# Transformer block: convolution, latent attention, feed-forward, gated projection and final norm

A Trainium2 kernel in Tile, and a series of changes to it. Each change is traced through the code, then its result is given.

The kernel keeps activations transposed, channels on the 128 partitions and 1024 positions along the free dimension, and splits each fp32 operand of `gemm` into a high and a low float32r part so that `gemm` sums three products in PSUM. It runs the latent projections and the convolution branch, then eight attention heads in 64 query blocks, then the feed-forward groups, the gated projection and a final norm. Weights rotate through the `wraw`, `whi` and `wlo` slots of `wp`, scratch rotates through four `tmp` slots, and PSUM gives two `big` and four `small` slots. The tensor engine follows the code's order because of `manual_schedule`, while the other engines are ordered by tracked dependences and by slots. `tick` counts an estimated clock, and `defer` places the norm work between the matmuls of later units.

## The inputs

The reference program's inputs, by name, type and shape:

~~~text
x: float32 [1, 1024, 1024]
p: float32 [1, 1, 1024, 256]
norm_mix_g: float32 [1, 1024]
w_in: float32 [1, 1024, 1952]
conv_w: float32 [1, 3, 512]
q_norm_g: float32 [1, 256]
w_uq: float32 [1, 256, 768]
kv_norm_g: float32 [1, 128]
w_ukv: float32 [1, 128, 1024]
w_o: float32 [1, 1024, 1024]
norm_ffn_g: float32 [1, 1024]
w_up: float32 [1, 1024, 5632]
ffn_conv_w: float32 [1, 3, 5632]
ffn_conv_b: float32 [1, 5632]
w_down: float32 [1, 2816, 1024]
ple_norm_g: float32 [1, 1024]
w_ple_gate: float32 [1, 1024, 1024]
w_ple_proj: float32 [1, 256, 1024]
final_norm_g: float32 [1024]
~~~

## The kernel

This version passes the check below.

~~~python
from contextlib import ExitStack
import concourse.bass as bass
import concourse.tile as tile
from concourse import mybir
from concourse._compat import with_exitstack
F32 = mybir.dt.float32
FR = mybir.dt.float32r
I32 = mybir.dt.int32
AF = mybir.ActivationFunctionType
ALU = mybir.AluOpType
AX = mybir.AxisListType
P = 128
S = 1024
D = 1024
H = 8
NC_ = D // P
NFF = 22
EPS = 1e-6
SCALE = 96.0 ** -0.5
GROUPS = [4, 4, 4, 4, 3, 3]
V_MIX, V_FFN, V_PLE, V_FIN, V_Q, V_KV, V_CW, V_FW, V_FB = 0, 8, 16, 24, 32, 34, 35, 47, 179
NV = 223
U_CONV, U_OC, U_OM, U_UP, U_GATE, U_PROJ = 0, 12, 16, 20, 64, 72
@with_exitstack
def tile_block(ctx, tc, xT, pT, wlat, wun, wdn, wuq, wukv, vecs, cst, out):
    nc = tc.nc
    mm = nc.tensor.matmul
    act = nc.scalar.activation
    tt = nc.vector.tensor_tensor
    ptt = nc.gpsimd.tensor_tensor
    stt = nc.vector.scalar_tensor_tensor
    ctx.enter_context(tc.manual_schedule(engines={mybir.EngineType.PE}))
    def pool(name, side, bufs=1):
        st = ExitStack()
        p = st.enter_context(tc.tile_pool(name=name, bufs=bufs, side=side, reuse_waits="tile"))
        return p, st.close
    const, const_done = pool("const", "left")
    wp, wp_done = pool("wp", "left", 2)
    tmp, tmp_done = pool("tmp", "left", 4)
    ps = ctx.enter_context(tc.tile_pool(name="ps", bufs=2, space=bass.MemoryType.PSUM))
    dram = ctx.enter_context(tc.tile_pool(name="dram", bufs=1, space=bass.MemoryType.DRAM))
    f = lambda t: t.bitcast(F32)
    HALF = [slice(0, 512), slice(512, 1024)]
    tpool = [tmp]
    def ft(dt=F32, shape=None):
        return tpool[0].tile(shape or [P, S], dt, name="tmp")
    def big():
        return ps.tile([P, S], F32, name="big")
    def small():
        return ps.tile([P, 512], F32, name="small", bufs=4)
    def halves(p):
        return [p[:, s] for s in HALF]
    def pieces(acc):
        if isinstance(acc, list):
            return [(acc[i], HALF[i]) for i in range(2)]
        return [(acc, slice(0, S))]
    clock = [0.0]
    later = []
    def defer(us, fn):
        later.append((clock[0] + us, len(later), fn))
    def tick(us):
        clock[0] += us
        while True:
            due = [x for x in later if x[0] <= clock[0]]
            if not due:
                return
            x = min(due)
            later.remove(x)
            x[2]()
    def flush():
        while later:
            x = min(later)
            later.remove(x)
            x[2]()
    vec = const.tile([P, NV], F32, name="vec")
    nc.scalar.dma_start(out=vec, in_=vecs)
    ident = const.tile([P, P], F32, name="ident")
    ones = const.tile([P, 1], F32, name="ones")
    nc.vector.memset(ones, 1.0)
    eps = const.tile([P, 1], F32, name="eps")
    nc.vector.memset(eps, EPS)
    onesr = const.tile([P, P], FR, name="onesr")
    nc.vector.memset(f(onesr), 1.0)
    def vc(i):
        return vec[:, i:i + 1]
    def load_raw(src, n=1024, eng=None):
        raw = wp.tile([P, n], F32, name="wraw", bufs=3)
        (eng or nc.sync).dma_start(out=raw, in_=src)
        return raw
    def load_unit(src, n=1024):
        raw = load_raw(src, n)
        wh = wp.tile([P, n], FR, name="whi")
        wl = wp.tile([P, n], FR, name="wlo")
        act(out=wh, in_=raw, func=AF.Copy)
        ptt(out=wl, in0=raw, in1=f(wh), op=ALU.subtract)
        return wh, wl
    def gemm(acc, wh, wl, xh, xl, first, last, sl=HALF):
        hv = acc if isinstance(acc, list) else halves(acc)
        for p, s in zip(hv, sl):
            mm(p, wh, xh[:, s], start=first, stop=False)
        for p, s in zip(hv, sl):
            mm(p, wh, xl[:, s], start=False, stop=False)
        for p, s in zip(hv, sl):
            mm(p, wl, xh[:, s], start=False, stop=last)
        tick(0.00127 * sum(x.stop - x.start for x in sl))
    def blocks(acc, w, base, xh, xl, ks, n):
        for k in ks:
            c = slice((base + k) * P, (base + k) * P + P)
            gemm(acc, w[0][:, c], w[1][:, c], xh[k], xl[k], k == 0, k == n - 1)
    def unit_gemm(u, xh, xl, acc=None):
        w = load_unit(wun[u])
        acc = acc or big()
        blocks(acc, w, 0, xh, xl, range(8), 8)
        return acc
    def rsqrt(y, v, t):
        ts = nc.vector.tensor_scalar
        yi = y.bitcast(I32)
        ts(out=yi, in0=v.bitcast(I32), scalar1=1, scalar2=None, op0=ALU.logical_shift_right)
        ts(out=yi, in0=yi, scalar1=-1.0, scalar2=float(0x5F3759DF), op0=ALU.mult, op1=ALU.add)
        for _ in range(3):
            act(out=t, in_=y, func=AF.Square)
            stt(out=t, in0=t, scalar=-0.5, in1=v, op0=ALU.mult, op1=ALU.mult)
            stt(out=y, in0=t, scalar=1.5, in1=y, op0=ALU.add, op1=ALU.mult)
    def rbc(ss, dim, r, wait, then, gap=0.5, sh=None, sl=None):
        n = ss.shape[1]
        sh = sh or ft(FR)[:, 0:n]
        sl = sl or ft(FR)[:, 0:n]
        nc.vector.tensor_copy(out=sh, in_=ss)
        tt(out=sl, in0=ss, in1=f(sh), op=ALU.subtract)
        q = ft()[:, 0:n]
        parts = [slice(c, min(c + 512, n)) for c in range(0, n, 512)]
        def part(i):
            s = parts[i]
            p = small()[:, 0:s.stop - s.start]
            mm(p, onesr, sh[:, s], start=True, stop=False)
            mm(p, onesr, sl[:, s], start=False, stop=True)
            act(out=ss[:, s], in_=p, func=AF.Identity, scale=1.0 / dim, bias=eps)
            rsqrt(r[:, s], ss[:, s], q[:, s])
            if i + 1 < len(parts):
                defer(gap, lambda: part(i + 1))
            else:
                then(r)
        defer(wait, lambda: part(0))
    def rbc_last(ss, dim, then):
        n = ss.shape[1] // P
        p8 = small()
        for t in range(n):
            mm(p8[:, t:t + 1], ss[:, t * P:t * P + P], ones, start=True, stop=True)
        v, y, t = [const.tile([P, n], F32, name=m) for m in ("rv", "ry", "rt")]
        nc.vector.tensor_scalar(out=v, in0=p8[:, 0:n], scalar1=1.0 / dim, scalar2=EPS, op0=ALU.mult, op1=ALU.add)
        act(out=t, in_=v, func=AF.Sqrt)
        nc.vector.reciprocal(out=y, in_=t)
        stt(out=t, in0=y, scalar=-0.5, in1=y, op0=ALU.mult, op1=ALU.mult)
        tt(out=t, in0=t, in1=v, op=ALU.mult)
        stt(out=y, in0=t, scalar=1.5, in1=y, op0=ALU.add, op1=ALU.mult)
        p = small()[:, 0:n * P]
        for t in range(n):
            mm(p[:, t * P:t * P + P], y[:, t:t + 1].to_broadcast([P, P]), ident, start=True, stop=True)
        then(p)
    def conv3(src, w, bias):
        t = ft()
        if bias is None:
            act(out=t, in_=src, func=AF.Copy, scale=vc(w + 1))
        else:
            act(out=t, in_=src, func=AF.Identity, scale=vc(w + 1), bias=vc(bias))
        stt(out=t[:, 1:S], in0=src[:, 0:S - 1], scalar=vc(w), in1=t[:, 1:S], op0=ALU.mult, op1=ALU.add)
        stt(out=t[:, 0:S - 1], in0=src[:, 1:S], scalar=vc(w + 2), in1=t[:, 0:S - 1], op0=ALU.mult, op1=ALU.add)
        return t
    def split(src, hi, lo, eng=None):
        nc.scalar.copy(out=hi, in_=src)
        (eng or nc.gpsimd).tensor_tensor(out=lo, in0=src, in1=f(hi), op=ALU.subtract)
    def split_gain(x, g, hi, lo):
        act(out=hi, in_=x, func=AF.Copy, scale=g)
        stt(out=lo, in0=x, scalar=g, in1=f(hi), op0=ALU.mult, op1=ALU.subtract)
    def square_acc(ss, x, first, eng=None):
        if first:
            act(out=ss, in_=x, func=AF.Square)
        else:
            q = ft()[:, 0:x.shape[1]]
            act(out=q, in_=x, func=AF.Square)
            (eng or nc.gpsimd).tensor_tensor(out=ss, in0=ss, in1=q, op=ALU.add)
    def times(out_, acc, b):
        for p, s in pieces(acc):
            tt(out=out_[:, s], in0=p, in1=b[:, s], op=ALU.mult)
    latp, lat_done = pool("latp", "left")
    hp, h_done = pool("hp", "right")
    rawp, raw_done = pool("rawp", "right")
    qh = [latp.tile([P, S], FR, name=f"qh{i}") for i in range(2)]
    ql = [latp.tile([P, S], FR, name=f"ql{i}") for i in range(2)]
    kvh = latp.tile([P, S], FR, name="kvh")
    kvl = latp.tile([P, S], FR, name="kvl")
    T = latp.tile([P, S], F32, name="ropet")
    kth = [latp.tile([P, S], FR, name=f"kth{i}") for i in range(3)]
    ktl = [latp.tile([P, S], FR, name=f"ktl{i}") for i in range(3)]
    hh = [hp.tile([P, S], FR, name=f"hh{c}") for c in range(NC_)]
    hl = [hp.tile([P, S], FR, name=f"hl{c}") for c in range(NC_)]
    ss = rawp.tile([P, S], F32, name="ss")
    pq = [big(), big()]
    pkv = [small(), small()]
    pkr = [small(), small()]
    for c in range(NC_):
        raw = load_raw(wlat[c], 448)
        x = ft()
        if c == 0:
            for s in HALF:
                nc.sync.dma_start(out=x[:, s], in_=xT[c][:, s])
        else:
            nc.sync.dma_start(out=x, in_=xT[c])
        if c == 1:
            nc.sync.dma_start(out=ident, in_=cst[:, S:S + P])
        wh = wp.tile([P, 512], FR, name="whi")
        wl = wp.tile([P, 384], FR, name="wlo")
        nc.vector.tensor_copy(out=wh[:, 0:384], in_=raw[:, 0:384])
        nc.vector.tensor_copy(out=wh[:, 448:512], in_=raw[:, 384:448])
        for s in (HALF if c == 0 else [slice(0, S)]):
            split_gain(x[:, s], vc(V_MIX + c), hh[c][:, s], hl[c][:, s])
        tt(out=wl, in0=raw[:, 0:384], in1=f(wh)[:, 0:384], op=ALU.subtract)
        tt(out=wh[:, 384:448], in0=raw[:, 384:448], in1=f(wh)[:, 448:512], op=ALU.subtract)
        square_acc(ss, x, c == 0)
        a, z = c == 0, c == NC_ - 1
        gemm(pq[0], wh[:, 0:128], wl[:, 0:128], hh[c], hl[c], a, z)
        gemm(pq[1], wh[:, 128:256], wl[:, 128:256], hh[c], hl[c], a, z)
        gemm(pkv, wh[:, 256:384], wl[:, 256:384], hh[c], hl[c], a, z)
        for h in range(2):
            mm(pkr[h], wh[:, 384:512], hh[c][:, HALF[h]], start=a, stop=False)
        for h in range(2):
            mm(pkr[h], wh[:, 384:512], hl[c][:, HALF[h]], start=False, stop=z)
        tick(0.87)
    nc.sync.dma_start(out=T, in_=cst[:, 0:S])
    rawq = [rawp.tile([P, S], F32, name=f"rawq{i}") for i in range(2)]
    rawkv = rawp.tile([P, S], F32, name="rawkv")
    rawkr = rawp.tile([P, S], F32, name="rawkr")
    nc.vector.tensor_copy(out=rawq[0], in_=pq[0])
    nc.scalar.copy(out=rawq[1], in_=pq[1])
    krt = ft()
    for h in range(2):
        s = HALF[h]
        nc.scalar.copy(out=rawkv[:, s], in_=pkv[h])
        nc.scalar.copy(out=krt[64:128, s], in_=pkr[h][0:64])
        tt(out=rawkr[64:128, s], in0=pkr[h][64:128], in1=krt[64:128, s], op=ALU.add)
    def lat_norm(rows, dim, g, his, los):
        for i, t in enumerate(rows):
            square_acc(ss, t, i == 0)
        def then(r):
            for i, t in enumerate(rows):
                stt(out=t, in0=t, scalar=vc(g + i), in1=r, op0=ALU.mult, op1=ALU.mult)
                split(t, his[i], los[i])
        r = rawp.tile([P, S], F32, name="rbc")
        defer(14.0, lambda: rbc(ss, dim, r, 6.0, then, sh=kth[1], sl=kth[2]))
    r1 = [None]
    def lat_q():
        for t in rawq:
            ptt(out=t, in0=t, in1=r1[0], op=ALU.mult)
        lat_norm(rawq, 256, V_Q, qh, ql)
    def lat_kv():
        ptt(out=rawkv, in0=rawkv, in1=r1[0], op=ALU.mult)
        lat_norm([rawkv], 128, V_KV, [kvh], [kvl])
    def k_split(b, r, c, src):
        act(out=kth[b][r, c], in_=src, func=AF.Copy, scale=SCALE)
        stt(out=ktl[b][r, c], in0=src, scalar=SCALE, in1=f(kth[b])[r, c], op0=ALU.mult, op1=ALU.subtract)
    def lat_kr():
        tt(out=rawkr[64:128], in0=rawkr[64:128], in1=r1[0][64:128], op=ALU.mult)
        tt(out=rawkr[64:128], in0=rawkr[64:128], in1=T[64:128], op=ALU.mult)
        sw = ft()
        nc.scalar.copy(out=sw[64:96], in_=rawkr[96:128])
        nc.scalar.copy(out=sw[96:128], in_=rawkr[64:96])
        tt(out=sw[64:128], in0=sw[64:128], in1=rawkr[64:128], op=ALU.add)
        k_split(0, slice(64, 128), slice(0, S), sw[64:128])
        for i in range(1, 3):
            nc.vector.tensor_copy(out=kth[i][64:128], in_=f(kth[0])[64:128])
            nc.vector.tensor_copy(out=ktl[i][64:128], in_=f(ktl[0])[64:128])
    def set_r1(r):
        r1[0] = r
        defer(10, lat_q)
        defer(42, lat_kv)
        defer(80, lat_kr)
    rbc(ss, D, hp.tile([P, S], F32, name="rbc"), 6.0, set_r1)
    ycp, yc_done = pool("ycp", "left")
    yh, yl = [], []
    for b in range(4):
        pc = unit_gemm(U_CONV + 3 * b, hh, hl)
        t0 = ft()
        times(t0, pc, r1[0])
        pg = unit_gemm(U_CONV + 3 * b + 1, hh, hl)
        ptt(out=t0, in0=t0, in1=r1[0], op=ALU.mult)
        tt(out=t0, in0=pg, in1=t0, op=ALU.mult)
        t1 = conv3(t0, V_CW + 3 * b, None)
        ptt(out=t1, in0=t1, in1=r1[0], op=ALU.mult)
        pb = unit_gemm(U_CONV + 3 * b + 2, hh, hl)
        tt(out=t1, in0=pb, in1=t1, op=ALU.mult)
        a = ycp.tile([P, S], FR, name=f"ych{b}")
        z = ycp.tile([P, S], FR, name=f"ycl{b}")
        split(t1, a, z)
        yh.append(a)
        yl.append(z)
    flush()
    raw_done()
    h_done()
    yp, y_done = pool("yp", "right")
    atp, at_done = pool("atp", "right")
    YH = [yp.tile([P, S], FR, name=f"ymh{i}") for i in range(4)]
    YL = [yp.tile([P, S], FR, name=f"yml{i}") for i in range(4)]
    V = [atp.tile([P, H, P], FR, name=f"v{k}") for k in range(8)]
    kwh = atp.tile([P, 512], FR, name="kwh")
    kwl = atp.tile([P, 512], FR, name="kwl")
    raw = load_raw(wukv)
    vwh = atp.tile([P, 512], FR, name="vwh")
    vwl = atp.tile([P, 512], FR, name="vwl")
    nc.scalar.copy(out=vwh, in_=raw[:, 512:1024])
    ptt(out=vwl, in0=raw[:, 512:1024], in1=f(vwh), op=ALU.subtract)
    nc.scalar.copy(out=kwh, in_=raw[:, 0:512])
    ptt(out=kwl, in0=raw[:, 0:512], in1=f(kwh), op=ALU.subtract)
    def v_chunk(k):
        c = slice(k * P, k * P + P)
        p = small()
        mm(p, kvh[:, c], vwh, start=True, stop=False)
        mm(p, kvh[:, c], vwl, start=False, stop=False)
        mm(p, kvl[:, c], vwh, start=False, stop=True)
        p3 = p.rearrange("p (h v) -> p h v", v=64)
        nc.scalar.copy(out=V[k][:, :, 0:64], in_=p3)
        tt(out=V[k][:, :, 64:128], in0=p3, in1=f(V[k])[:, :, 0:64], op=ALU.subtract)
        tick(0.65)
    def k_pair(h, n):
        p = small()
        c = slice(h * 64, h * 64 + P)
        gemm([p], kwh[:, c], kwl[:, c], kvh, kvl, True, True, [HALF[n]])
        for i in range(2):
            k_split((h + i) % 3, slice(0, 64), HALF[n], p[i * 64:i * 64 + 64])
    uq = [None]
    def q_head(h, n):
        if h % 2 == 0 and n == 0:
            uq[0] = load_unit(wuq[h // 2], 512)
        if n == 0:
            qT[h] = [atp.tile([P, S], FR, name=m, bufs=2) for m in ("qth", "qtl")]
        p = small()
        s = HALF[n]
        wh, wl = uq[0]
        for k in range(2):
            c = slice(k * 256 + (h % 2) * P, k * 256 + (h % 2) * P + P)
            gemm([p], wh[:, c], wl[:, c], qh[k], ql[k], k == 0, k == 1, [s])
        q = ft()[:, 0:512]
        tt(out=q, in0=p, in1=T[:, s], op=ALU.mult)
        split(q, qT[h][0][:, s], qT[h][1][:, s])
    qT = {}
    x1d = dram.tile([NC_, P, S], F32, name="x1d")
    oc = {}
    ow = {}
    def out_conv(d, ks):
        if d % 2 == 0 and ks[0] == 0:
            ow[d // 2] = load_unit(wun[U_OC + d // 2])
        if d not in oc:
            oc[d] = [small(), small()] if d == 7 else big()
        blocks(oc[d], ow[d // 2], d % 2 * 4, yh, yl, ks, 4)
        if ks[-1] == 3:
            x = ft()
            nc.sync.dma_start(out=x, in_=xT[d])
            for p, s in pieces(oc[d]):
                tt(out=x[:, s], in0=p, in1=x[:, s], op=ALU.add)
            nc.sync.dma_start(out=x1d[d], in_=x)
    NT = 8 * H
    E_ = {}
    PT = {}
    def scores(i):
        h = i // 8
        c = slice(i % 8 * P, i % 8 * P + P)
        qa, qz = qT[h]
        ka, kz = kth[h % 3], ktl[h % 3]
        p = big()
        for s in HALF:
            mm(p[:, s], qa[:, c], ka[:, s], start=True, stop=False)
        for s in HALF:
            mm(p[:, s], qa[:, c], kz[:, s], start=False, stop=False)
        for s in HALF:
            mm(p[:, s], qz[:, c], ka[:, s], start=False, stop=True)
        m = const.tile([P, 1], F32, name="mx", bufs=4)
        su = const.tile([P, 1], F32, name="sm", bufs=4)
        nc.vector.tensor_reduce(m, p, AX.X, ALU.max, negate=True)
        e = ft()
        act(out=e, in_=p, func=AF.Exp, bias=m, accum_out=su)
        nc.vector.reciprocal(out=su, in_=su)
        if i % 8 in (0, 2, 3, 5, 6):
            act(out=e, in_=e, func=AF.Copy, scale=su)
        else:
            nc.vector.tensor_scalar(out=e, in0=e, scalar1=su, scalar2=None, op0=ALU.mult)
        E_[i] = e
        tick(1.3)
    def transposes(i):
        if i % 2 == 0:
            PT[i // 2] = (ptp.tile([P, 8, 256], FR, name="pth"), ptp.tile([P, 8, 256], FR, name="ptl"))
        pth, ptl = PT[i // 2]
        e = E_.pop(i)
        qs = slice(i % 2 * P, i % 2 * P + P)
        for g in range(2):
            t = small().rearrange("p (k q) -> p k q", q=P)
            for k in range(4):
                nc.tensor.transpose(t[:, k, :], e[:, (g * 4 + k) * P:(g * 4 + k) * P + P], ident)
            ks = slice(g * 4, g * 4 + 4)
            nc.scalar.copy(out=pth[:, ks, qs], in_=t)
            tt(out=ptl[:, ks, qs], in0=t, in1=f(pth)[:, ks, qs], op=ALU.subtract)
        tick(0.87)
    def values(j):
        h = j // 4
        pth, ptl = PT.pop(j)
        o = small()[:, 0:256]
        for k in range(8):
            if k < 7:
                mm(o, V[k][:, h, :], pth[:, k, :], start=k == 0, stop=False)
            mm(o[0:64], V[k][:, h, 0:64], ptl[:, k, :], start=False, stop=False)
        mm(o, V[7][:, h, :], pth[:, 7, :], start=False, stop=True)
        b = slice(h % 2 * 64, h % 2 * 64 + 64)
        c = slice(j % 4 * 256, j % 4 * 256 + 256)
        y = yp.tile([P, 256], F32, name="yt", bufs=3)
        nc.scalar.copy(out=y[b], in_=o[64:128])
        tt(out=y[b], in0=o[0:64], in1=y[b], op=ALU.add)
        nc.gpsimd.tensor_copy(out=YH[h // 2][b, c], in_=y[b])
        ptt(out=YL[h // 2][b, c], in0=y[b], in1=f(YH[h // 2])[b, c], op=ALU.subtract)
        tick(1.75)
    out_conv(0, [0, 1, 2])
    out_conv(1, [0, 1, 2])
    for k in range(2):
        v_chunk(k)
        out_conv(k, [3])
    for d in range(2, NC_):
        if d == 7:
            scores(0)
        out_conv(d, [0, 1, 2, 3])
        if d == 7:
            scores(1)
        v_chunk(d)
        if d in (3, 4):
            k_pair(0, d - 3)
        if d in (4, 5):
            q_head(0, d - 4)
    yc_done()
    ptp, pt_done = pool("ptp", "left", 2)
    for i in range(NT):
        h = i // 8
        if i + 2 < NT:
            scores(i + 2)
        transposes(i)
        if i % 2 == 0 and i >= 2:
            values(i // 2 - 1)
        if i % 8 in (0, 1) and h % 2 == 1 and h < H - 1:
            k_pair(h + 1, i % 8)
        if i % 8 in (2, 4) and h < H - 1:
            q_head(h + 1, i % 8 // 2 - 1)
    at_done()
    pt_done()
    lat_done()
    xp, x_done = pool("xp", "left")
    x1 = [xp.tile([P, S], F32, name=f"x{c}") for c in range(NC_)]
    for d in range(NC_):
        nc.sync.dma_start(out=x1[d], in_=x1d[d])
    accs = {}
    ws = {}
    def out_mla(d, ks):
        if d % 2 == 0 and ks[0] == 0:
            ws[d // 2] = load_unit(wun[U_OM + d // 2])
        if d not in accs:
            accs[d] = [small(), small()] if d == 2 else big()
        blocks(accs[d], ws[d // 2], d % 2 * 4, YH, YL, ks, 4)
    out_mla(0, [0, 1, 2])
    out_mla(1, [0, 1, 2])
    values(NT // 2 - 1)
    out_mla(2, [0, 1, 2])
    ss = xp.tile([P, S], F32, name="ss")
    hh = [xp.tile([P, S], FR, name=f"hh{c}") for c in range(NC_)]
    hl = [xp.tile([P, S], FR, name=f"hl{c}") for c in range(NC_)]
    for d in range(NC_):
        out_mla(d, [3] if d < 3 else [0, 1, 2, 3])
        for p, s in pieces(accs[d]):
            tt(out=x1[d][:, s], in0=p, in1=x1[d][:, s], op=ALU.add)
        split_gain(x1[d], vc(V_FFN + d), hh[d], hl[d])
        square_acc(ss, x1[d], d == 0)
    y_done()
    gp, g_done = pool("gp", "right", 6)
    tmpb, tmpb_done = pool("tmpb", "right", 4)
    tpools = [tmp, tmpb]
    cnt = [0]
    r2 = [None]
    pend = []
    def ff_evac(c, j, acc, ab):
        a = ft()
        times(a, acc, r2[0])
        ab.append(conv3(a, V_FW + 3 * (2 * c + j), V_FB + 2 * c + j))
        if j == 0:
            act(out=ab[0], in_=ab[0], func=AF.Silu)
        else:
            g, u = ab
            tt(out=g, in0=g, in1=u, op=ALU.mult)
            a = gp.tile([P, S], FR, name="guh")
            z = gp.tile([P, S], FR, name="gul")
            split(g, a, z)
            done[c] = (a, z)
    def ff_chunk(c):
        ab = []
        tpool[0] = tmpb if c % 2 else tmp
        for j in range(2):
            acc = unit_gemm(U_UP + 2 * c + j, hh, hl, [small(), small()] if c == 1 and j == 0 else None)
            if r2[0] is None:
                pend.append((c, j, acc, ab))
            else:
                ff_evac(c, j, acc, ab)
    def set_r2(r):
        r2[0] = r
        while pend:
            ff_evac(*pend.pop(0))
    ph, wj = [], []
    def prep(src, lst):
        raw = load_raw(src)
        pair = (gp.tile([P, S], FR, name="guh"), gp.tile([P, S], FR, name="gul"))
        split(raw, *pair, nc.vector)
        lst.append(pair)
    done = {}
    rbc(ss, D, xp.tile([P, S], F32, name="rbc"), 9.0, set_r2)
    nxt = 0
    col = 0
    c0 = 0
    for g, n in enumerate(GROUPS):
        last = g == len(GROUPS) - 1
        ahead = c0 + n + 1 if g < len(GROUPS) - 2 else NFF
        while nxt < ahead:
            ff_chunk(nxt)
            nxt += 1
        for d in range(NC_):
            if last and d in (0, 1, 3):
                prep(*[(pT[0], ph), (pT[1], ph), None, (wun[U_PROJ], wj)][d])
            if d % 2 == 0:
                w = load_unit(wdn[:, col:col + 2 * n * P], 2 * n * P)
                col += 2 * n * P
            p = big()
            blocks(p, w, d % 2 * n, [done[c0 + k][0] for k in range(n)], [done[c0 + k][1] for k in range(n)], range(n), n)
            tt(out=x1[d], in0=p, in1=x1[d], op=ALU.add)
            if last:
                if d == 0:
                    ss = xp.tile([P, S], F32, name="ss")
                    hh, hl = [], []
                hh.append(xp.tile([P, S], FR, name=f"hh{d}"))
                hl.append(xp.tile([P, S], FR, name=f"hl{d}"))
                split_gain(x1[d], vc(V_PLE + d), hh[d], hl[d])
                square_acc(ss, x1[d], d == 0)
        c0 += n
    prep(wun[U_PROJ + 1], wj)
    r3 = [None]
    gate_pend = []
    PARTS = [(0, 512), (512, 768), (768, 1024)]
    sf = [xp.tile([P, b - a], F32, name=f"sf{i}") for i, (a, b) in enumerate(PARTS)]
    def gate_evac(i, d, pg, pj):
        a, b = PARTS[i]
        s = slice(a, b)
        g = ft()[:, 0:b - a]
        tt(out=g, in0=pg, in1=r3[0][:, s], op=ALU.mult)
        act(out=g, in_=g, func=AF.Sigmoid)
        if b == S and d == NC_ - 1:
            act(out=const.tile([P, 1], F32, name="warm"), in_=g[:, 0:1], func=AF.Sqrt)
        z = ft()[:, 0:b - a]
        tt(out=z, in0=pj, in1=g, op=ALU.mult)
        tt(out=x1[d][:, s], in0=x1[d][:, s], in1=z, op=ALU.add)
        square_acc(sf[i], x1[d][:, s], d == 0, nc.vector)
        if b == S and d < 3:
            act(out=x1[d][:, s], in_=x1[d][:, s], func=AF.Copy, scale=vc(V_FIN + d))
    def set_r3(r):
        r3[0] = r
        while gate_pend:
            gate_evac(*gate_pend.pop(0))
    def final(i):
        a, b = PARTS[i]
        def run(r):
            if b == S:
                rs = ft()[:, 0:b - a]
                nc.scalar.copy(out=rs, in_=r)
            def put(d):
                o = x1[d][:, a:b]
                if b == S and d < 3:
                    ptt(out=o, in0=o, in1=rs, op=ALU.mult)
                else:
                    stt(out=o, in0=o, scalar=vc(V_FIN + d), in1=r, op0=ALU.mult, op1=ALU.mult)
                (nc.scalar if b == S and d % 2 else nc.sync).dma_start(out=out[d][:, a:b], in_=o)
            for d in range(NC_):
                if b == S:
                    put(d)
                else:
                    defer(6.0 + 2.4 * d, lambda d=d: put(d))
        return run
    rbc(ss, D, xp.tile([P, S], F32, name="rbc"), 8.0, set_r3)
    for i, (a, b) in enumerate(PARTS):
        s = slice(a, b)
        for d in range(NC_):
            w = load_unit(wun[U_GATE + d])
            if i == 0 and d in (2, 3):
                pg, pj = small(), small()
            else:
                p = big()
                pg, pj = p[:, 0:b - a], p[:, 512:512 + b - a]
            for k in range(2):
                c = slice((d % 4 * 2 + k) * P, (d % 4 * 2 + k) * P + P)
                gemm([pj], wj[d // 4][0][:, c], wj[d // 4][1][:, c], ph[k][0], ph[k][1], k == 0, k == 1, [s])
            for k in range(NC_):
                c = slice(k * P, k * P + P)
                gemm([pg], w[0][:, c], w[1][:, c], hh[k], hl[k], k == 0, k == NC_ - 1, [s])
            if r3[0] is None:
                gate_pend.append((i, d, pg, pj))
            else:
                gate_evac(i, d, pg, pj)
        if b < S:
            rbc(sf[i], D, xp.tile([P, b - a], F32, name="rf"), 5.0, final(i))
        else:
            rbc_last(sf[i], D, final(i))
    flush()
    tmpb_done()
    g_done()
    x_done()
    tmp_done()
    wp_done()
    const_done()
def _constants():
    import numpy as np
    dim = 32
    pos = np.arange(S, dtype=np.float32)
    inv = (np.float32(10000.0) ** (-np.arange(0, dim, 2, dtype=np.float32) / np.float32(dim))).astype(np.float32)
    ang = pos[None, :] * inv[:, None]
    cos, sin = np.cos(ang), np.sin(ang)
    c = np.zeros((P, S + P), np.float32)
    c[0:64, 0:S] = 1.0
    c[64:80, 0:S] = cos
    c[80:96, 0:S] = cos
    c[96:112, 0:S] = -sin
    c[112:128, 0:S] = sin
    c[:, S:] = np.eye(P, dtype=np.float32)
    return c
def kernel(**inputs):
    import numpy as np
    import concourse.bacc as bacc
    from concourse.bass_utils import run_bass_kernel_spmd
    a = {k: np.asarray(v) for k, v in inputs.items()}
    cat = np.concatenate
    def chunks(w):
        return w.reshape(-1, P, w.shape[1])
    def unit(w):
        return np.ascontiguousarray(chunks(w).transpose(1, 0, 2)).reshape(P, -1)
    def units_dk(w, per):
        k, n = w.shape[0] // P, w.shape[1] // P
        t = w.reshape(k, P, n // per, per, P).transpose(2, 1, 3, 0, 4)
        return [t[i].reshape(P, -1) for i in range(n // per)]
    w_in, w_o, w_up, w_dn = a["w_in"][0], a["w_o"][0], a["w_up"][0], a["w_down"][0]
    us = []
    for b in range(4):
        for o in (0, 1024, 512):
            us.append(unit(w_in[:, o + b * P:o + b * P + P]))
    us += units_dk(w_o[0:512], 2)
    us += units_dk(w_o[512:1024], 2)
    for c in range(NFF):
        for o in (0, NFF * P):
            us.append(unit(w_up[:, o + c * P:o + c * P + P]))
    dn = []
    c0 = 0
    for n in GROUPS:
        dn += units_dk(w_dn[c0 * P:(c0 + n) * P], 2)
        c0 += n
    for d in range(NC_):
        us.append(unit(a["w_ple_gate"][0][:, d * P:d * P + P]))
    us += units_dk(a["w_ple_proj"][0], 4)
    def swap(w):
        return cat([w[..., 16:32], w[..., 0:16]], -1)
    kr = w_in[:, 1920:1952]
    wlat = cat([w_in[:, 1536:1952], swap(kr)], 1).reshape(NC_, P, 448)
    uq = a["w_uq"][0].reshape(2, P, H, 96)
    uq = cat([uq, swap(uq[..., 64:96])], -1)
    uq = uq.reshape(2, P, 4, 256).transpose(2, 1, 0, 3).reshape(4, P, 512)
    ukv = a["w_ukv"][0].reshape(P, H, 2, 64).transpose(0, 2, 1, 3).reshape(P, 1024)
    def col(v):
        return v.reshape(-1, P).T
    def convw(w):
        n = w.shape[1] // P
        return w.reshape(3, n, P).transpose(2, 1, 0)
    fw = convw(a["ffn_conv_w"][0]).reshape(P, 2, NFF, 3).transpose(0, 2, 1, 3).reshape(P, -1)
    fb = col(a["ffn_conv_b"][0]).reshape(P, 2, NFF).transpose(0, 2, 1).reshape(P, -1)
    vecs = cat([col(a["norm_mix_g"][0]), col(a["norm_ffn_g"][0]), col(a["ple_norm_g"][0]),
                col(a["final_norm_g"]), col(a["q_norm_g"][0]), col(a["kv_norm_g"][0]),
                convw(a["conv_w"][0]).reshape(P, -1), fw, fb], 1)
    arrs = {
        "xT": a["x"][0].T.reshape(NC_, P, S),
        "pT": a["p"][0, 0].T.reshape(2, P, S),
        "wlat": wlat,
        "wun": np.stack(us),
        "wdn": cat(dn, 1),
        "wuq": uq,
        "wukv": ukv,
        "vecs": vecs,
        "cst": _constants(),
    }
    nc = bacc.Bacc("TRN2", target_bir_lowering=False, num_devices=1, dynamic_dma_scratch_size=1024)
    arrays, args = {}, []
    for k, v in arrs.items():
        v = np.ascontiguousarray(v)
        assert v.dtype == np.float32
        arrays[f"in_{k}_dram"] = v
        args.append(nc.dram_tensor(f"in_{k}_dram", v.shape, F32, kind="ExternalInput").ap())
    args.append(nc.dram_tensor("out_0_dram", (NC_, P, S), F32, kind="ExternalOutput").ap())
    with tile.TileContext(nc, schedule_with_timeline_sim=True) as tc:
        tile_block(tc, *args)
    r = run_bass_kernel_spmd(nc, [arrays], core_ids=[0])
    o = r.results[0]["out_0_dram"]
    return np.ascontiguousarray(o.reshape(D, S).T).reshape(1, S, D)
~~~

## The check

Each version is built for the chip and then run in the instruction-level simulator with its race detector on. The run must end, and the outputs must be finite and agree with the reference within bounds. A version can fail by a data race (a PSUM bank conflict among them), a semaphore race, a deadlock, NaN or inf, wrong values, a read of memory that it has not written, or a refusal by the build. The simulator fills memory that was never written with NaN and refuses most reads of bytes that still belong to an earlier tile. Tile gives a tile its slot at its first write; tiles of one tag take their slots in the order in which the code first writes them, while other ready work may be reordered; a deadlock over slots is found when the kernel is built.

## Change 1, to the kernel above

~~~diff
--- before.py
+++ after.py
@@ -304,8 +304,8 @@
     kwh = atp.tile([P, 512], FR, name="kwh")
     kwl = atp.tile([P, 512], FR, name="kwl")
     raw = load_raw(wukv)
-    vwh = atp.tile([P, 512], FR, name="vwh")
-    vwl = atp.tile([P, 512], FR, name="vwl")
+    vwh = wp.tile([P, 512], FR, name="whi")
+    vwl = wp.tile([P, 512], FR, name="wlo")
     nc.scalar.copy(out=vwh, in_=raw[:, 512:1024])
     ptt(out=vwl, in0=raw[:, 512:1024], in1=f(vwh), op=ALU.subtract)
     nc.scalar.copy(out=kwh, in_=raw[:, 0:512])
~~~

The change takes `vwh` and `vwl` from the rotating `whi` and `wlo` tags of `wp` instead of from tiles of their own in `atp`. Two things are to be checked: whether the 512-column tiles fit the slots that `load_unit` shares under those tags, and whether every `v_chunk` read of `vwh` and `vwl` can precede the first write of the tile that takes their slot.

`load_unit` makes `whi` and `wlo` tiles of up to 1024 columns, and a tag's slots have the size of its largest tile. The 512 columns of `vwh` and `vwl` therefore fit. Each tag has two slots.

`v_chunk` reads `vwh` until `v_chunk(7)` in the turn `d == 7`, so one `whi` slot is held until then. The other passes from the unit of `d == 0`, which ends in `out_conv(1, [3])`, to the unit of `d == 2`, which ends at `d == 3`, and then to the unit of `d == 4`, which must also serve `out_conv` at `d == 5`.

Still in the turn `d == 4`, `q_head(0, 0)` calls `load_unit(wuq[0], 512)`, whose `act(out=wh, in_=raw, func=AF.Copy)` needs a third `whi` slot. Under `manual_schedule` its matmuls stand ahead of those of `d == 5` and of `v_chunk(7)`. They wait for `wh`, `wh` waits for a slot, and both holders wait for matmuls behind them. Later loads then fill the three `wraw` slots, and nothing moves.

Verdict: it deadlocks.

Result: the version deadlocked.

~~~text
DeadlockException: Deadlock detected!
Tile whi_1535 (needed by I-1537, InstActivation from kernel.py::94) is waiting for a slot of tag 'whi' (without tag= or offset=, a tile's tag is its name) of pool 'wp' (bufs=2); all of that tag's slots are held by whi_1317, whi_1486.
Tile wraw_2888 (needed by I-2889, InstDMACopy from kernel.py::88) is waiting for a slot of tag 'wraw' (without tag= or offset=, a tile's tag is its name) of pool 'wp' (bufs=3); all of that tag's slots are held by wraw_1533, wraw_1598, wraw_2178.
If the tiles on a line above must be live at the same time, raise bufs= for their tag or give some of them another tag.
  line 700, in kernel: with tile.TileContext(nc, schedule_with_timeline_sim=True) as tc:
~~~

## Change 2, to the kernel above

~~~diff
--- before.py
+++ after.py
@@ -121,10 +121,10 @@
             act(out=t, in_=y, func=AF.Square)
             stt(out=t, in0=t, scalar=-0.5, in1=v, op0=ALU.mult, op1=ALU.mult)
             stt(out=y, in0=t, scalar=1.5, in1=y, op0=ALU.add, op1=ALU.mult)
-    def rbc(ss, dim, r, wait, then, gap=0.5, sh=None, sl=None):
+    def rbc(ss, dim, r, wait, then, gap=0.5):
         n = ss.shape[1]
-        sh = sh or ft(FR)[:, 0:n]
-        sl = sl or ft(FR)[:, 0:n]
+        sh = ft(FR)[:, 0:n]
+        sl = ft(FR)[:, 0:n]
         nc.vector.tensor_copy(out=sh, in_=ss)
         tt(out=sl, in0=ss, in1=f(sh), op=ALU.subtract)
         q = ft()[:, 0:n]
@@ -239,14 +239,14 @@
         nc.scalar.copy(out=krt[64:128, s], in_=pkr[h][0:64])
         tt(out=rawkr[64:128, s], in0=pkr[h][64:128], in1=krt[64:128, s], op=ALU.add)
     def lat_norm(rows, dim, g, his, los):
+        ssx = ft()
         for i, t in enumerate(rows):
-            square_acc(ss, t, i == 0)
+            square_acc(ssx, t, i == 0)
         def then(r):
             for i, t in enumerate(rows):
                 stt(out=t, in0=t, scalar=vc(g + i), in1=r, op0=ALU.mult, op1=ALU.mult)
                 split(t, his[i], los[i])
-        r = rawp.tile([P, S], F32, name="rbc")
-        defer(14.0, lambda: rbc(ss, dim, r, 6.0, then, sh=kth[1], sl=kth[2]))
+        rbc(ssx, dim, rawp.tile([P, S], F32, name="rbc"), 20.0, then)
     r1 = [None]
     def lat_q():
         for t in rawq:
@@ -343,21 +343,25 @@
         split(q, qT[h][0][:, s], qT[h][1][:, s])
     qT = {}
     x1d = dram.tile([NC_, P, S], F32, name="x1d")
-    oc = {}
-    ow = {}
-    def out_conv(d, ks):
-        if d % 2 == 0 and ks[0] == 0:
-            ow[d // 2] = load_unit(wun[U_OC + d // 2])
-        if d not in oc:
-            oc[d] = [small(), small()] if d == 7 else big()
-        blocks(oc[d], ow[d // 2], d % 2 * 4, yh, yl, ks, 4)
-        if ks[-1] == 3:
-            x = ft()
-            nc.sync.dma_start(out=x, in_=xT[d])
-            for p, s in pieces(oc[d]):
-                tt(out=x[:, s], in0=p, in1=x[:, s], op=ALU.add)
-            nc.sync.dma_start(out=x1d[d], in_=x)
-    NT = 8 * H
+    for k in range(4):
+        v_chunk(k)
+    for d in range(NC_):
+        if d % 2 == 0:
+            w = load_unit(wun[U_OC + d // 2])
+        x = ft()
+        nc.sync.dma_start(out=x, in_=xT[d])
+        p = big()
+        blocks(p, w, d % 2 * 4, yh, yl, range(4), 4)
+        tt(out=x, in0=p, in1=x, op=ALU.add)
+        nc.sync.dma_start(out=x1d[d], in_=x)
+        if d < 4:
+            v_chunk(4 + d)
+        if d in (3, 4):
+            k_pair(0, d - 3)
+        if d in (5, 6):
+            q_head(0, d - 5)
+    yc_done()
+    ptp, pt_done = pool("ptp", "left", 2)
     E_ = {}
     PT = {}
     def scores(i):
@@ -415,24 +419,9 @@
         nc.gpsimd.tensor_copy(out=YH[h // 2][b, c], in_=y[b])
         ptt(out=YL[h // 2][b, c], in0=y[b], in1=f(YH[h // 2])[b, c], op=ALU.subtract)
         tick(1.75)
-    out_conv(0, [0, 1, 2])
-    out_conv(1, [0, 1, 2])
-    for k in range(2):
-        v_chunk(k)
-        out_conv(k, [3])
-    for d in range(2, NC_):
-        if d == 7:
-            scores(0)
-        out_conv(d, [0, 1, 2, 3])
-        if d == 7:
-            scores(1)
-        v_chunk(d)
-        if d in (3, 4):
-            k_pair(0, d - 3)
-        if d in (4, 5):
-            q_head(0, d - 4)
-    yc_done()
-    ptp, pt_done = pool("ptp", "left", 2)
+    NT = 8 * H
+    scores(0)
+    scores(1)
     for i in range(NT):
         h = i // 8
         if i + 2 < NT:
@@ -553,9 +542,8 @@
         act(out=g, in_=g, func=AF.Sigmoid)
         if b == S and d == NC_ - 1:
             act(out=const.tile([P, 1], F32, name="warm"), in_=g[:, 0:1], func=AF.Sqrt)
-        z = ft()[:, 0:b - a]
-        tt(out=z, in0=pj, in1=g, op=ALU.mult)
-        tt(out=x1[d][:, s], in0=x1[d][:, s], in1=z, op=ALU.add)
+        tt(out=g, in0=pj, in1=g, op=ALU.mult)
+        tt(out=x1[d][:, s], in0=x1[d][:, s], in1=g, op=ALU.add)
         square_acc(sf[i], x1[d][:, s], d == 0, nc.vector)
         if b == S and d < 3:
             act(out=x1[d][:, s], in_=x1[d][:, s], func=AF.Copy, scale=vc(V_FIN + d))
~~~

The change gives the latent norms `tmp` scratch and an immediate `rbc` call, moves the first `scores` after a simpler convolution-output loop, and drops `z` in `gate_evac`. Two things are to be checked: whether `uq[0]` and `w` keep their `whi` and `wlo` slots until their last matmuls, and whether `ssx`, `sh` and `sl` leave `tmp` slots enough for the work that precedes their release.

`whi` and `wlo` have two slots each, and the loop fills them in the order of the units for `d` 0, 2 and 4, then `uq[0]` at `d == 5`, then the unit for `d == 6`. `uq[0]` takes the slot of the `d == 2` unit, finished at `d == 3`. The `d == 6` unit takes that of the `d == 4` unit, whose last matmuls at `d == 5` stand before `q_head(0, 0)`. `uq[0]` is read until `q_head(1, 1)` at `i == 4`, and the next `load_unit` is at `i == 10`. No third slot is needed.

A `gemm` ticks 1.30. `lat_q` runs after gemm 14, where `t0`, `ssx`, `sh` and `sl` fill `tmp` and the tile of `conv3` waits. Both parts of `rbc` follow gemms 30 and 31, inside `pc` of `b == 1`. Until there `big` slots come from `pc` and `pg` of `b == 0`, which are read into the existing `t0`. The parts' matmuls free `sh` and `sl` for `conv3` and `q`.

`lat_kv` runs after gemm 39, and its parts follow gemms 55 and 56, ahead of the `pg` of `b == 2` at gemm 57. `pb` of `b == 1` and `pc` of `b == 2` reuse `big` slots read into that turn's `t0`.

Verdict: it passes the check.

Result: the version passed the check.

## Change 3, on top of change 2

~~~diff
--- before.py
+++ after.py
@@ -121,10 +121,10 @@
             act(out=t, in_=y, func=AF.Square)
             stt(out=t, in0=t, scalar=-0.5, in1=v, op0=ALU.mult, op1=ALU.mult)
             stt(out=y, in0=t, scalar=1.5, in1=y, op0=ALU.add, op1=ALU.mult)
-    def rbc(ss, dim, r, wait, then, gap=0.5):
+    def rbc(ss, dim, r, wait, then, gap=0.5, sh=None, sl=None):
         n = ss.shape[1]
-        sh = ft(FR)[:, 0:n]
-        sl = ft(FR)[:, 0:n]
+        sh = sh or ft(FR)[:, 0:n]
+        sl = sl or ft(FR)[:, 0:n]
         nc.vector.tensor_copy(out=sh, in_=ss)
         tt(out=sl, in0=ss, in1=f(sh), op=ALU.subtract)
         q = ft()[:, 0:n]
@@ -239,14 +239,14 @@
         nc.scalar.copy(out=krt[64:128, s], in_=pkr[h][0:64])
         tt(out=rawkr[64:128, s], in0=pkr[h][64:128], in1=krt[64:128, s], op=ALU.add)
     def lat_norm(rows, dim, g, his, los):
-        ssx = ft()
         for i, t in enumerate(rows):
-            square_acc(ssx, t, i == 0)
+            square_acc(ss, t, i == 0)
         def then(r):
             for i, t in enumerate(rows):
                 stt(out=t, in0=t, scalar=vc(g + i), in1=r, op0=ALU.mult, op1=ALU.mult)
                 split(t, his[i], los[i])
-        rbc(ssx, dim, rawp.tile([P, S], F32, name="rbc"), 20.0, then)
+        r = rawp.tile([P, S], F32, name="rbc")
+        defer(14.0, lambda: rbc(ss, dim, r, 6.0, then, sh=kth[1], sl=kth[2]))
     r1 = [None]
     def lat_q():
         for t in rawq:
@@ -304,8 +304,8 @@
     kwh = atp.tile([P, 512], FR, name="kwh")
     kwl = atp.tile([P, 512], FR, name="kwl")
     raw = load_raw(wukv)
-    vwh = atp.tile([P, 512], FR, name="vwh")
-    vwl = atp.tile([P, 512], FR, name="vwl")
+    vwh = wp.tile([P, 512], FR, name="whi")
+    vwl = wp.tile([P, 512], FR, name="wlo")
     nc.scalar.copy(out=vwh, in_=raw[:, 512:1024])
     ptt(out=vwl, in0=raw[:, 512:1024], in1=f(vwh), op=ALU.subtract)
     nc.scalar.copy(out=kwh, in_=raw[:, 0:512])
~~~

The change returns the latent norms to `ss` and a deferred `rbc` with `kth[1]` and `kth[2]` as scratch, and takes `vwh` and `vwl` from the `whi` and `wlo` tags. Two things are to be checked: whether each `rbc` finishes with `kth[1]` and `kth[2]` before `lat_kr` fills them, and whether `v_chunk` can finish with `vwh` and `vwl` before a later `load_unit` needs their slots.

`lat_norm` rewrites `ss` with squares of `rows`, and `rbc` reads that same `ss`. At 1.30 per `gemm`, `r1` is set after gemm 6, which ends the first use of `ss`. `lat_q` runs after gemm 14, its `rbc` fills `kth[1]` and `kth[2]` after gemm 25, and its parts follow gemms 30 and 31. `lat_kv` runs after gemm 39, fills them again after gemm 50, and its parts follow gemms 55 and 56. `lat_kr` is due at 87.8 and runs after gemm 68. Its copies into rows 64 to 127 come after the last matmul that reads the scratch, and tracked dependences hold them for it; `k_pair` writes rows 0 to 63 later still.

`vwh` and `vwl` take one of two slots per tag, each 1024 columns wide, so 512 fit. The unit of `d == 0` takes the other, and the unit of `d == 2` follows it after the matmuls of `d == 1`. `v_chunk(4 + d)` reaches `v_chunk(7)` at `d == 3`. The next `load_unit`, at `d == 4`, has its matmuls behind that call, so both slots are free by then. `uq[0]` at `d == 5` takes the second, and the unit of `d == 6` replaces that of `d == 4`.

Verdict: it passes the check.

Result: the version passed the check.

## Change 4, on top of change 3

~~~diff
--- before.py
+++ after.py
@@ -304,8 +304,8 @@
     kwh = atp.tile([P, 512], FR, name="kwh")
     kwl = atp.tile([P, 512], FR, name="kwl")
     raw = load_raw(wukv)
-    vwh = wp.tile([P, 512], FR, name="whi")
-    vwl = wp.tile([P, 512], FR, name="wlo")
+    vwh = atp.tile([P, 512], FR, name="vwh")
+    vwl = atp.tile([P, 512], FR, name="vwl")
     nc.scalar.copy(out=vwh, in_=raw[:, 512:1024])
     ptt(out=vwl, in0=raw[:, 512:1024], in1=f(vwh), op=ALU.subtract)
     nc.scalar.copy(out=kwh, in_=raw[:, 0:512])
@@ -545,8 +545,6 @@
         tt(out=g, in0=pj, in1=g, op=ALU.mult)
         tt(out=x1[d][:, s], in0=x1[d][:, s], in1=g, op=ALU.add)
         square_acc(sf[i], x1[d][:, s], d == 0, nc.vector)
-        if b == S and d < 3:
-            act(out=x1[d][:, s], in_=x1[d][:, s], func=AF.Copy, scale=vc(V_FIN + d))
     def set_r3(r):
         r3[0] = r
         while gate_pend:
~~~

The change moves `vwh` and `vwl` back to tiles of their own in `atp` and removes the `V_FIN` scaling of `x1[d]` at the end of `gate_evac`. Two things are to be checked: whether `atp` has room for `vwh` and `vwl` until the last `v_chunk`, and whether both branches of `put` store slices that carry the `V_FIN` gain exactly once.

`vwh` and `vwl` have 512 fp32 columns, 2 KiB per partition each, under tags that no other tile uses, and `atp` stays open until `at_done()`, long after `v_chunk(7)`. `atp` holds 56 KiB with them and `yp` 35 KiB. On the left are `wp` 28, `tmp` 16, `latp` 52, `ycp` or `ptp` 32, and `const` under 3 KiB. The sum is below 222 KiB of the 224 KiB per partition that the Trainium skill's page "SBUF — State Buffer" gives, and the code asks for `dynamic_dma_scratch_size=1024`. This place holds.

`put` has two branches. The `stt` branch multiplies `o` by `vc(V_FIN + d)` and by `r`. The branch `if b == S and d < 3:` runs `ptt(out=o, in0=o, in1=rs, op=ALU.mult)`, where `rs` is a copy of `r` and holds no gain.

In the version it starts from, the gain for that second branch came from the activation at the end of `gate_evac`, which is now gone, and no other line applies `V_FIN` to the slices of that branch. Columns 768 to 1023 of `x1[0]`, `x1[1]` and `x1[2]` are normalised and stored without the gain: channels 0 to 383 of the last 256 positions.

Verdict: it gives wrong values.

Result: the version gave wrong values.

~~~text
output 0 (1, 1024, 1024): relative error 3.041e-01 (under 2e-2 is asked for); farthest at (0, 776, 337): 3.938169479370117 for 850.6415405273438
~~~
